# A change to a kernel

A Trainium2 kernel in raw Bass. Each change is traced through the code before it is run; then its result is given, and at the end why.

## The inputs

From the reference program:

~~~python
D_MODEL = 1024
BATCH = 1
SEQ = 4096
DEPTH = 1
CHUNK = 64
D_MIX = D_MODEL
SB_HEADS = 8
SB_HEAD_DIM = 64
SB_WIDTH = SB_HEADS * SB_HEAD_DIM
LRU_WIDTH = D_MIX - SB_WIDTH
LRU_BLOCKS = 8
LRU_BLOCK_W = LRU_WIDTH // LRU_BLOCKS
CONV_W = 4
RG_C = 8.0
Q_BLOCK = 128
N_GROUPS = 4
EXPERTS_PER_GROUP = 8
N_EXPERTS = N_GROUPS * EXPERTS_PER_GROUP
TOP_K_FINE = 2
D_EXPERT = 512
EPS = 1e-6
IN_COLS = 3 * SB_WIDTH + 2 * LRU_WIDTH
kernel_name = "hymba_stickbreak_rglru_hiermoe"
_drawn_inputs = setup_inputs
def setup_inputs(seed: int = 0) -> dict:
    key = jax.random.key(seed)
    ks = jax.random.split(key, 24)
    f32 = jnp.float32
    nrm = lambda k, shp, fan: jax.random.normal(k, shp, f32) * (fan ** -0.5)
    u_dec = jax.random.uniform(ks[10], (LRU_WIDTH,), f32, 0.9, 0.999)
    a0 = u_dec ** (1.0 / RG_C)
    lam = jnp.log(a0) - jnp.log1p(-a0)
    return {
        "x": jax.random.normal(ks[0], (BATCH, SEQ, D_MODEL), f32),
        "norm1_g": 1.0 + 0.05 * jax.random.normal(ks[1], (D_MODEL,), f32),
        "w_in": nrm(ks[2], (D_MODEL, IN_COLS), D_MODEL),
        "conv_w": nrm(ks[3], (CONV_W, LRU_WIDTH), CONV_W),
        "conv_b": 0.02 * jax.random.normal(ks[4], (LRU_WIDTH,), f32),
        "w_rgate": nrm(ks[5], (LRU_BLOCKS, LRU_BLOCK_W, LRU_BLOCK_W), LRU_BLOCK_W),
        "b_rgate": 0.02 * jax.random.normal(ks[6], (LRU_WIDTH,), f32),
        "w_igate": nrm(ks[7], (LRU_BLOCKS, LRU_BLOCK_W, LRU_BLOCK_W), LRU_BLOCK_W),
        "b_igate": 0.02 * jax.random.normal(ks[8], (LRU_WIDTH,), f32),
        "lam": lam,
        "sb_norm_g": 1.0 + 0.05 * jax.random.normal(ks[9], (SB_WIDTH,), f32),
        "lru_norm_g": 1.0 + 0.05 * jax.random.normal(ks[11], (LRU_WIDTH,), f32),
        "w_out": nrm(ks[12], (D_MIX, D_MODEL), D_MIX),
        "norm2_g": 1.0 + 0.05 * jax.random.normal(ks[13], (D_MODEL,), f32),
        "w_group": nrm(ks[14], (D_MODEL, N_GROUPS), D_MODEL),
        "b_group": 0.01 * jax.random.normal(ks[15], (N_GROUPS,), f32),
        "w_fine": nrm(ks[16], (D_MODEL, N_EXPERTS), D_MODEL),
        "b_fine": 0.01 * jax.random.normal(ks[17], (N_EXPERTS,), f32),
        "w_e_gate": nrm(ks[18], (N_EXPERTS, D_MODEL, D_EXPERT), D_MODEL),
        "w_e_up": nrm(ks[19], (N_EXPERTS, D_MODEL, D_EXPERT), D_MODEL),
        "w_e_down": nrm(ks[20], (N_EXPERTS, D_EXPERT, D_MODEL), D_EXPERT),
        "final_g": 1.0 + 0.05 * jax.random.normal(ks[21], (D_MODEL,), f32),
    }
def setup_inputs(seed=0):
    import zlib
    import numpy as np
    out = dict(_drawn_inputs(seed))
    spreads = {}
    factors = {'b_rgate': 6.326, 'b_igate': 5.089, 'b_group': 58.7, 'b_fine': 5.428}
    for name, (base, spread) in spreads.items():
        noise = np.random.default_rng([zlib.crc32(name.encode()), seed]).standard_normal(out[name].shape)
        drawn = base * np.exp(spread * noise) if base else spread * noise
        out[name] = __import__('jax').numpy.asarray(drawn.astype(out[name].dtype))
    for name, factor in factors.items():
        out[name] = (out[name] * factor).astype(out[name].dtype)
    return out
~~~

## The kernel

This version passes the check below. Parts that the changes do not touch are left out, as marked.

~~~python
from contextlib import ExitStack
import numpy as np
import concourse.bass as bass
from concourse import mybir
F32 = mybir.dt.float32
F32R = mybir.dt.float32r
BF16 = mybir.dt.bfloat16
I32 = mybir.dt.int32
U32 = mybir.dt.uint32
ALU = mybir.AluOpType
ACT = mybir.ActivationFunctionType
AX = mybir.AxisListType
P = 128
D = 1024
S = 4096
DC = D // P
# ... lines 17 to 31 left out
DE = 512
FC = DE // P
# ... lines 34 to 39 left out
PIECES = 4
# ... lines 41 to 55 left out
def hold(engine, k, semaphore, value):
    engine.wait_ge(semaphore, value)
    engine.sem_inc(k.passed, 1)
# ... lines 59 to 100 left out
class NormedGroups:
    def __init__(self, nc, k, io, sb, ps, sem, tag, normed=False):
# ... lines 103 to 107 left out
        self.hi = sb(tag + "u_hi", [P, DC, GT], F32R)
        self.lo = sb(tag + "u_lo", [P, DC, GT], F32R)
# ... lines 110 to 121 left out
    def load_after(self, sp, G):
        hold(sp, self.k, self.transposed, G * DC + DC)
# ... lines 124 to 155 left out
    def high(self, act, G, chunks=range(DC)):
        nc = self.nc
        for c in chunks:
            act.wait_ge(self.transposed, G * DC + c + 1)
            nc.scalar.activation(self.hi[:, c, :], self.tr[c % 2][:], ACT.Copy,
                                 scale=self.k.g_norm1[:, c:c + 1]).then_inc(self.hi_ready, 1)
    def low(self, dve, G, chunks=range(DC)):
        nc = self.nc
        for c in chunks:
            dve.wait_ge(self.hi_ready, G * DC + c + 1)
            nc.vector.scalar_tensor_tensor(self.lo[:, c, :], self.tr[c % 2][:], self.k.g_norm1[:, c:c + 1],
                                           f32(self.hi[:, c, :]), ALU.mult, ALU.subtract).then_inc(self.lo_ready, 1)
    def product(self, pe, G, bank, weights, col, chunks):
        nc = self.nc
        for c in chunks:
            pe.wait_ge(self.lo_ready, G * DC + c + 3)
            for n, (w, u) in enumerate(((weights.hi, self.hi), (weights.hi, self.lo), (weights.lo, self.hi))):
# ... lines 173 to 175 left out
    def leading_products(self, pe, G, banks, weights, cols, done):
        self.transpose(pe, G, 0)
        self.transpose(pe, G, 1)
        for c in range(DC):
            pe.wait_ge(weights.low_ready, c + 1)
# ... lines 181 to 186 left out
class SplitWeights:
    def __init__(self, nc, src, cols, sb, sem, tag, gain=None):
        self.nc, self.src, self.gain = nc, src, gain
        self.hi = sb(tag + "w_hi", [P, DC, cols], F32R)
        self.lo = sb(tag + "w_lo", [P, DC, cols], F32R)
        self.raw = sb(tag + "w_raw", [P, 2, cols])
        self.arrived = [sem(f"{tag}w_arrived{i}") for i in range(2)]
        self.high_ready = sem(tag + "w_high_ready")
        self.low_ready = sem(tag + "w_low_ready")
    def load(self, sp):
        for c in range(DC):
            if c >= 2:
                sp.wait_ge(self.low_ready, c - 1)
# ... lines 200 to 202 left out
    def high(self, act, chunks=range(DC)):
        for c in chunks:
            act.wait_ge(self.arrived[c % 2], 16 * (c // 2 + 1))
            self.nc.scalar.activation(self.hi[:, c, :], self.raw[:, c % 2, :], ACT.Copy,
                                      scale=self.factor(c)).then_inc(self.high_ready, 1)
    def low(self, dve, chunks=range(DC)):
        for c in chunks:
            dve.wait_ge(self.high_ready, c + 1)
            self.nc.vector.scalar_tensor_tensor(self.lo[:, c, :], self.raw[:, c % 2, :], self.factor(c),
                                                f32(self.hi[:, c, :]), ALU.mult, ALU.subtract).then_inc(self.low_ready, 1)
# ... lines 213 to 220 left out
def qkv(nc, k, io):
    with ExitStack() as outer:
        sb, ps, sem = alloc(nc, outer)
        weights = SplitWeights(nc, io.w_in[:, 0:3 * W_SB], 3 * W_SB, sb, sem, "qkv_")
        with ExitStack() as ctx:
# ... lines 226 to 248 left out
            def _(pe):
                with pe.Fori(0, NG) as G:
# ... lines 251 to 290 left out
            def _(act):
                ug.norm(act, 0)
                first_high(act, weights, ug)
                with act.Fori(0, NG - 1) as G:
# ... lines 295 to 316 left out
            def _(dve):
                nc.vector.memset(v[:], 0.0).then_inc(v_zeroed, 1)
                dve.wait_ge(v_zeroed, 1)
                dve.sem_inc(v_carried, NP)
                dve.sem_inc(ug.lo_ready, 2)
                dve.sem_inc(qk_low, 4)
                dve.sem_inc(dv_transposed, NP)
                dve.sem_inc(dv_staged, 2)
                ug.scale(dve, 0)
                first_low(dve, weights, ug)
                with dve.Fori(0, NG - 1) as G:
                    dve_group(dve, G, False)
                dve_group(dve, NG - 1, True)
            def store_qk(sp, G, m):
                dst_hi, dst_lo = (io.q_hi, io.q_lo) if m < 4 else (io.k_hi, io.k_lo)
                hold(sp, k, qk_low, G * 8 + m + 5)
# ... lines 333 to 335 left out
            def sp_group(sp, G, last):
# ... lines 337 to 340 left out
                for j in range(NP):
                    hold(sp, k, dv_staged, G * NP + j + 3)
# ... lines 343 to 347 left out
            def _(sp):
                for s in qk_stored:
                    sp.sem_inc(s, 32)
                for s in dv_stored:
                    sp.sem_inc(s, 16)
                ug.load(sp, 0)
                weights.load(sp)
                with sp.Fori(0, NG - 1) as G:
# ... lines 356 to 361 left out
def lru(nc, k, io):
    with ExitStack() as outer:
        sb, ps, sem = alloc(nc, outer)
        weights = SplitWeights(nc, io.w_in[:, 3 * W_SB:], 2 * W_LRU, sb, sem, "lru_")
# ... lines 366 to 368 left out
        with ExitStack() as ctx:
# ... lines 370 to 406 left out
            out_ready = sem("lru_out_ready")
# ... lines 408 to 413 left out
            def sp_stores(sp, G):
                for j in range(NL):
                    hold(sp, k, out_ready, G * NL + j + NL + 1)
# ... lines 417 to 419 left out
            def _(sp):
                for s in stored:
                    sp.sem_inc(s, 16)
# ... lines 423 to 431 left out
                with sp.Fori(1, NG - 1) as G:
# ... lines 433 to 439 left out
            def _(pe):
                pe.wait_ge(gates_loaded, 64)
                with pe.Fori(0, NG) as G:
# ... lines 443 to 456 left out
            def act_middle(act, G):
# ... lines 458 to 461 left out
                for j in range(NL):
                    act.wait_ge(g_done, G * NL + j + 1)
                    act.wait_ge(out_ready, G * NL + j + 1)
# ... lines 465 to 485 left out
            def _(act):
# ... lines 487 to 491 left out
                with act.Fori(1, NG - 1) as G:
# ... lines 493 to 518 left out
            def dve_tail(dve, G):
# ... lines 520 to 524 left out
                for j in range(NL):
                    dve.wait_ge(in_ready, G * NL + j + NL + 1)
                    dve.wait_ge(state_ready, G * NL + j + 1)
                    dve.wait_ge(out_ready, G * NL + j + 1)
                    nc.vector.tensor_tensor_scan(h[:, j, :], a[:, j, :], sq[:, j, :], state[:, j:j + 1],
                                                 ALU.mult, ALU.add).then_inc(h_ready, 1)
                for j in range(NL):
                    dve.wait_ge(h_ready, G * NL + j + NL + 1)
                    nc.vector.tensor_copy(state[:, j:j + 1], h[:, j, GT - 1:GT]).then_inc(state_ready, 1)
                    nc.vector.tensor_tensor(sq[:, j, :], h[:, j, :], gelu[:, j, :], ALU.mult).then_inc(out_ready, 1)
            def dve_slope(dve):
# ... lines 536 to 557 left out
                dve.sem_inc(slope_ready, 1)
            @block.vector
            def _(dve):
# ... lines 561 to 564 left out
                dve.sem_inc(x_carried, NL)
                dve.sem_inc(state_ready, NL)
                dve.sem_inc(ug.lo_ready, 2)
                dve.sem_inc(g_ready, NL)
                dve.sem_inc(out_ready, NL)
                dve.sem_inc(r_ready, 1)
                dve.sem_inc(i_ready, 1)
                dve.sem_inc(th_ready, NL)
                dve.sem_inc(h_ready, NL)
                dve.sem_inc(in_ready, NL)
                dve.sem_inc(ix_ready, NL)
# ... lines 576 to 578 left out
                with dve.Fori(1, NG - 1) as G:
# ... lines 580 to 587 left out
            def _(pool):
                nc.gpsimd.memset(gates[:], 0.0).then_inc(cleared, 1)
                with pool.Fori(0, NG) as G:
# ... lines 591 to 598 left out
def attention(nc, k, io):
# ... lines 600 to 604 left out
    with ExitStack() as ctx:
# ... lines 606 to 610 left out
        R = sb("att_R", [P, 3, 2, TT, GT])
# ... lines 612 to 644 left out
        def _(sp):
# ... lines 646 to 648 left out
            with sp.Fori(1, NP) as hp:
                for g in range(NG - 1, -1, -1):
                    hold(sp, k, av_done, 4 + (hp - 1) * K + 4 * (units.index((g, g)) + 1))
                    load_keys(sp, hp, g)
                    if g > 0:
                        hold(sp, k, av_done, 4 + (hp - 1) * K + 4 * (units.index((g, 0)) + 1))
# ... lines 655 to 712 left out
        def over_heads(engine, pair):
            for i in range(-SCORE_LEAD // 2, 0):
                pair(engine, 0, i, K)
            with engine.Fori(0, NP - 1) as hp:
# ... lines 717 to 763 left out
        def _(act):
            for s in stored:
                act.sem_inc(s, 16)
# ... lines 767 to 789 left out
        def _(dve):
            dve.sem_inc(stay_ready, 2)
            dve.sem_inc(scanned, 8)
            dve.sem_inc(av_done, 4)
            dve.sem_inc(out_copied, 2)
            for h in range(2):
                dve.sem_inc(rt_done[h], 12)
                dve.sem_inc(rt_copied[h], 1)
            over_heads(dve, dve_pair)
def mix(nc, k, io):
    with ExitStack() as outer:
        sb, ps, sem = alloc(nc, outer)
        weights = SplitWeights(nc, io.w_out, D, sb, sem, "mix_", gain=k.g_mix)
        with ExitStack() as ctx:
            sb, ps, sem = alloc(nc, ctx)
            RING = 4
# ... lines 806 to 809 left out
            hi = sb("mix_hi", [P, RING, DC, P], F32R)
            lo = sb("mix_lo", [P, RING, DC, P], F32R)
# ... lines 812 to 848 left out
            def groups(engine, group):
                group(engine, 0, True, False)
                with engine.Fori(1, NG - 1) as G:
# ... lines 852 to 858 left out
            def sp_group(sp, G, first, last):
                for t in range(RING):
                    T = G * RING + t
                    hold(sp, k, h_ready, T * 2 + 4)
                    if not last:
                        load(sp, G + 1, t)
                    hold(sp, k, u2_ready, T + 2)
# ... lines 866 to 868 left out
            def _(sp):
                for s in stored:
                    sp.sem_inc(s, 32)
# ... lines 872 to 906 left out
            def pe_group(pe, G, first, last):
                for t in range(RING):
# ... lines 909 to 918 left out
                    for half in range(2):
                        if not before:
                            pe.wait_ge(weights.low_ready, (half + 1) * DC // 2)
                        for n in range(2):
                            pe.wait_ge((half_ready, h_ready)[half], T * 2 + n + 1)
                            for c in range(half * NP, half * NP + NP):
                                for m, (a, w) in enumerate(((hi, weights.hi), (lo, weights.hi), (hi, weights.lo))):
# ... lines 926 to 940 left out
            def act_inputs(act, G, t):
# ... lines 942 to 944 left out
                nc.scalar.activation(hi[:, t, :, :], raw[:, t, :, :], ACT.Copy).then_inc(hi_ready, 1)
# ... lines 946 to 978 left out
            def dve_low(dve, G, t):
                T = G * RING + t
                dve.wait_ge(hi_ready, T + 1)
                nc.vector.tensor_tensor(lo[:, t, :, :], raw[:, t, :, :], f32(hi[:, t, :, :]), ALU.subtract).then_inc(lo_ready, 1)
            def dve_logits(dve, T):
                dve.wait_ge(logits_done, T + 3)
                nc.vector.tensor_tensor(k.logits[:, bass.ds(T * NR, NR)], logits[:], k.b_router[:], ALU.add).then_inc(logits_ready, 1)
            def dve_group(dve, G, first, last):
                for t in range(RING):
                    T = G * RING + t
                    dve.wait_ge(rms_ready, T + 2)
                    dve.wait_ge(h_ready, T * 2 + 2)
                    nc.vector.reciprocal(rinv[:], rms[:]).then_inc(rinv_ready, 1)
                    dve.wait_ge(rinv_ready, T + 2)
                    dve.wait_ge(x_loaded[t], G * 16 + 16)
                    dve.wait_ge(stored[t], G * 32 + 32)
                    for n in range(2):
                        cols = slice(n * GT, (n + 1) * GT)
                        dve.wait_ge(first_done, T * 2 + n + 1)
                        nc.vector.scalar_tensor_tensor(h[:, t, cols], half_out[0][n][:], rinv[:, 0:1], x[:, t, cols],
                                                       ALU.mult, ALU.add).then_inc(half_ready, 1)
                    if t < RING - 1:
                        dve_low(dve, G, t + 1)
                    elif not last:
                        dve_low(dve, G + 1, 0)
                    for n in range(2):
                        cols = slice(n * GT, (n + 1) * GT)
                        dve.wait_ge(second_done, T * 2 + n + 1 + 2 * RING)
                        dve.wait_ge(half_ready, T * 2 + n + 3)
                        nc.vector.scalar_tensor_tensor(h[:, t, cols], half_out[1][n][:], rinv[:, 1:2], h[:, t, cols],
                                                       ALU.mult, ALU.add).then_inc(h_ready, 1)
                    if not (first and t == 0):
                        dve_logits(dve, T - 1)
                    dve.wait_ge(rms2_ready, T + 2)
                    dve.wait_ge(u2_ready, T + 1)
                    nc.vector.reciprocal(rinv2[:], rms2[:]).then_inc(rinv2_ready, 1)
                    dve.wait_ge(rinv2_ready, T + 2)
                    nc.vector.scalar_tensor_tensor(u2[:, t, :], h[:, t, :], rinv2[:], g_norm2[:],
                                                   ALU.mult, ALU.mult).then_inc(u2_ready, 1)
            @block.vector
            def _(dve):
                for s, start in ((sums_done, 2), (sq2_ready, 2), (rms_ready, 1), (rinv_ready, 1), (second_done, 2 * RING),
                                 (half_ready, 2), (h_ready, 2), (squared, 1), (rms2_ready, 1), (rinv2_ready, 1),
                                 (u2_ready, 1), (u2_t_ready, 1), (logits_done, 2), (logits_ready, 1)):
                    dve.sem_inc(s, start)
                dve.wait_ge(params, 48)
                dve_low(dve, 0, 0)
                weights.low(dve)
                groups(dve, dve_group)
                dve_logits(dve, NT - 1)
class ExpertWeights:
    def __init__(self, nc, k, io, sb, sem):
        self.nc, self.k = nc, k
        self.src = [io.w_e_gate, io.w_e_up, io.w_e_down]
        self.chunks = [DC, DC, FC]
        self.raw = sb("ew_raw", [P, MATRICES, WM])
        self.hi = sb("ew_hi", [P, MATRICES, WM], F32R)
        self.lo = sb("ew_lo", [P, MATRICES, WM], F32R)
        self.loaded = [sem(f"ew_loaded{m}") for m in range(MATRICES)]
        self.high_ready = [sem(f"ew_high_ready{m}") for m in range(MATRICES)]
        self.low_ready = [sem(f"ew_low_ready{m}") for m in range(MATRICES)]
    def load(self, sp, e):
        for m in range(MATRICES):
            if not isinstance(e, int):
                hold(sp, self.k, self.low_ready[m], e * PIECES)
            elif e > 0:
                sp.wait_ge(self.low_ready[m], e * PIECES)
            one = self.src[m][bass.ds(e, 1)].rearrange("e (c p) n -> p (e c) n", p=P)
            sp.dma_start(self.raw[:, m, :].rearrange("p (c n) -> p c n", c=self.chunks[m]), one).then_inc(self.loaded[m], 16)
    def high(self, act, m, e):
        act.wait_ge(self.loaded[m], e * 16 + 16)
        for i in range(PIECES):
            cols = slice(i * WM // PIECES, (i + 1) * WM // PIECES)
            self.nc.scalar.activation(self.hi[:, m, cols], self.raw[:, m, cols], ACT.Copy).then_inc(self.high_ready[m], 1)
    def low(self, engine, m, e, pieces=range(PIECES)):
        for i in pieces:
            cols = slice(i * WM // PIECES, (i + 1) * WM // PIECES)
            engine.wait_ge(self.high_ready[m], e * PIECES + i + 1)
            engine.tensor_tensor(self.lo[:, m, cols], self.raw[:, m, cols], f32(self.hi[:, m, cols]),
# ... lines 1058 to 1064 stand in the diff
    with ExitStack() as ctx:
        sb, ps, sem = alloc(nc, ctx)
        NR = NGRP + NE
        iota_i = sb("rt_iota_i", [P, P], I32)
        iota = sb("rt_iota", [P, P])
        token_i, token_f = sb("rt_token_i", [P, NT], I32), sb("rt_token_f", [P, NT])
        small = lambda name, *shape: sb("rt_" + name, [P, NT, *shape])
        g_max, g_dist, g_exp, g_sum, g_prob = small("g_max"), small("g_dist", NGRP), small("g_exp", NGRP), small("g_sum"), small("g_prob")
        g_eq, g_cand, g_first, g_hot, g_pen = small("g_eq", NGRP), small("g_cand", NGRP), small("g_first"), small("g_hot", NGRP), small("g_pen", NGRP)
        fines = sb("rt_fines", [P, TOPK, NT * NE])
        fine = [fines[:, i, :].rearrange("p (t e) -> p t e", e=NE) for i in range(TOPK)]
        top, first = [small(f"top{i}") for i in range(TOPK)], [small(f"first{i}") for i in range(TOPK)]
        hots = sb("rt_hots", [P, TOPK, NT * NE])
        hot = [hots[:, i, :].rearrange("p (t e) -> p t e", e=NE) for i in range(TOPK)]
        eq, cand = small("eq", NE), small("cand", NE)
        dist, ratio, denom, share = small("dist"), small("ratio"), small("denom"), small("share")
        both = sb("rt_both", [P, NT * NE], BF16)
        seg = sb("rt_seg", [P, NE, NT])
        sums = sb("rt_sums", [P, 2, NE * NT])
        totals, upto = (sums[:, i, :].rearrange("p (e t) -> p e t", t=NT) for i in range(2))
        base = sb("rt_base", [P, NE, NT])
        slot_all, picked = eq, cand
        slot_f = small("slot_f")
        count_f, tiles_f, end_f, start_f, ones_e = (sb("rt_" + n, [P, NE]) for n in ("count_f", "tiles_f", "end_f", "start_f", "ones_e"))
        count_i = sb("rt_count_i", [P, NE], I32)
        tiles_i = sb("rt_tiles_i", [P, NE], I32)
        lane_i, row_i = (sb("rt_" + n, [P, NT], I32) for n in ("lane_i", "row_i"))
        lane_f, row_f = (sb("rt_" + n, [P, TOPK, NT]) for n in ("lane_f", "row_f"))
        BT = 8
        lane_hot = fines[:].rearrange("p b (t n) -> p b t n", t=BT)
        row_facts = [room[:].rearrange("p b n -> p (b n)")[:, 0:BT * 2 * WIDE].rearrange("p (t f n) -> p t f n", t=BT, f=2)
                     for room in (hots, sums)]
        later, token_code = small("later"), sb("rt_token_code", [P, TOPK, NT])
        weight = sb("rt_weight", [P, TOPK, NT])
        slot_i = sb("rt_slot_i", [P, NT], I32)
        code_i = sb("rt_code_i", [P, WIDE], I32)
        prefix = [ps(f"rt_prefix{i}", [P, GT]) for i in range(2)]
        total = [ps(f"rt_total{i}", [P, GT]) for i in range(2)]
        place = ps("rt_place", [P, 2 * WIDE])
        tables = ps("rt_tables", [1, 2 * P])
        met, tile_facts = sb("rt_met", [P, 2, NE]), sb("rt_tile_facts", [P, 2])
        facts_ready, tables_done = sem("rt_facts_ready"), sem("rt_tables_done")
        placed, hot_ready = sem("rt_placed"), sem("rt_hot_ready")
        iota_ready, step, g_exp_ready, ratio_ready = sem("rt_iota_ready"), sem("rt_step"), sem("rt_g_exp_ready"), sem("rt_ratio_ready")
        counted = sem("rt_counted")
        g_dist_ready, dist_ready, both_ready = sem("rt_g_dist_ready"), sem("rt_dist_ready"), sem("rt_both_ready")
        logits = k.logits[:].rearrange("p (t n) -> p t n", n=NR)
        weights = k.weights
        block = ctx.enter_context(nc.Block())
        def spread(ap, n):
            return ap.unsqueeze(2).to_broadcast([P, NT, n])
        def along(n):
            return iota[:, 0:n].unsqueeze(1).to_broadcast([P, NT, n])
        @block.gpsimd
        def _(pool):
            nc.gpsimd.iota(iota_i[:], pattern=[[1, P]], base=0, channel_multiplier=0)
            nc.gpsimd.iota(token_i[:], pattern=[[P, NT]], base=0, channel_multiplier=1)
            nc.gpsimd.memset(ones_e[:], 1.0)
            nc.gpsimd.memset(seg[:], 1.0).then_inc(iota_ready, 1)
            pool.wait_ge(iota_ready, 1)
            nc.gpsimd.memset(seg[:, :, 0:1], 0.0).then_inc(iota_ready, 1)
            for m in range(MATRICES):
                weights.low(pool, m, 0)
        @block.sync
        def _(sp):
            for e in range(2):
                weights.load(sp, e)
        @block.scalar
        def _(act):
            act.wait_ge(g_dist_ready, 1)
            nc.scalar.activation(g_exp[:], g_dist[:], ACT.Exp).then_inc(g_exp_ready, 1)
            act.wait_ge(dist_ready, 1)
            nc.scalar.activation(ratio[:], dist[:], ACT.Exp).then_inc(ratio_ready, 1)
            for m in range(MATRICES):
                weights.high(act, m, 0)
        @block.tensor
# ... lines 1141 to 1159 left out
        def _(dve):
# ... lines 1161 to 1165 left out
            def done(sem_ready):
                dve.sem_inc(sem_ready, 1)
# ... lines 1168 to 1265 left out
def experts(nc, k, io):
    with ExitStack() as ctx:
        sb, ps, sem = alloc(nc, ctx)
        weights = k.weights
        index = {use: sb(f"ex_index_{use}", [P, 1], I32) for use in ("x", "h", "first", "later")}
        acc, out, junk = sb("ex_acc", [P, D]), sb("ex_out", [P, D]), sb("ex_junk", [P, D])
        g_final = sb("ex_g_final", [P, D])
        total, rms, rinv = sb("ex_total", [P, 1]), sb("ex_rms", [P, 1]), sb("ex_rinv", [P, 1])
        xg = sb("ex_xg", [P, D])
        x_hi, x_lo = sb("ex_x_hi", [P, DC, P], F32R), sb("ex_x_lo", [P, DC, P], F32R)
        silu = sb("ex_silu", [P, DE])
        hidden = sb("ex_hidden", [P, DE])
        h_hi, h_lo = sb("ex_h_hi", [P, FC, P], F32R), sb("ex_h_lo", [P, FC, P], F32R)
        y = sb("ex_y", [P, D])
        gate, up = ps("ex_gate", [P, DE]), ps("ex_up", [P, DE])
        h_tr = [ps(f"ex_h_tr{i}", [P, GT])[:, 0:2 * P] for i in range(2)]
        x_tr = [ps(f"ex_x_tr{i}", [P, GT]) for i in range(2)]
        down = [ps(f"ex_down{i}", [P, GT]) for i in range(2)]
        index_ready, h_index_ready = sem("ex_index_ready"), sem("ex_h_index_ready")
        first_index_ready, out_free = sem("ex_first_index_ready"), sem("ex_out_free")
        gathered = k.x_gathered
        x_transposed = [sem(f"ex_x_transposed{i}") for i in range(2)]
        x_hi_ready = [sem(f"ex_x_hi_ready{i}") for i in range(2)]
        x_lo_ready = [sem(f"ex_x_lo_ready{i}") for i in range(2)]
        gate_done, up_done = sem("ex_gate_done"), sem("ex_up_done")
        silu_ready = sem("ex_silu_ready")
        hidden_ready = sem("ex_hidden_ready")
        h_transposed = [sem(f"ex_h_transposed{i}") for i in range(2)]
        h_hi_ready = [sem(f"ex_h_hi_ready{i}") for i in range(2)]
        h_lo_ready = sem("ex_h_lo_ready")
        down_done = [sem(f"ex_down_done{i}") for i in range(2)]
        y_ready = [sem(f"ex_y_ready{i}") for i in range(2)]
        h_gathered, h_scattered, out_scattered = k.h_gathered, k.h_scattered, k.out_scattered
        params = sem("ex_params")
        squared, rms_ready, rinv_ready, out_ready = (sem("ex_" + n) for n in ("squared", "rms_ready", "rinv_ready", "out_ready"))
        block = ctx.enter_context(nc.Block())
        def tiles(engine):
            return engine.value_load(k.tile_count[0:1, 0:1], min_val=NE, max_val=MAX_TILES)
        def expert(engine, T):
            return engine.value_load(k.tile_expert[0:1, bass.ds(T, 1)], min_val=0, max_val=NE - 1)
        def last_tile(engine, T):
            return engine.to_reg(engine.value_load(k.tile_last[0:1, bass.ds(T, 1)], min_val=0, max_val=1))
        @block.sync
        def _(sp):
            sp.dma_start(g_final[:], io.final_g.unsqueeze(0).partition_broadcast(P)).then_inc(params, 16)
            with sp.Fori(2, NE) as e:
                weights.load(sp, e)
        @block.gpsimd
        def _(pool):
            def x_index(T):
                nc.gpsimd.tensor_copy(index["x"][:], k.ids[:, 0, bass.ds(T, 1)]).then_inc(index_ready, 1)
            def gather_x():
                pool.indirect_dma_start(out=xg[:], out_offset=None, in_=io.u2,
                                        in_offset=bass.IndirectOffsetOnAxis(ap=index["x"][:], axis=0)).then_inc(gathered, 16)
            def h_index(T):
                nc.gpsimd.tensor_copy(index["h"][:], k.ids[:, 0, bass.ds(T, 1)]).then_inc(h_index_ready, 1)
            def gather_h():
                pool.indirect_dma_start(out=acc[:], out_offset=None, in_=io.h,
                                        in_offset=bass.IndirectOffsetOnAxis(ap=index["h"][:], axis=0)).then_inc(h_gathered, 16)
            def next_x(T):
                hold(pool, k, x_transposed[1], T)
                x_index(T)
                hold(pool, k, index_ready, T + 1)
                gather_x()
            def next_h(T):
                hold(pool, k, h_scattered, T * 16)
                h_index(T)
                hold(pool, k, h_index_ready, T + 1)
                gather_h()
            def free_out(T):
                if not isinstance(T, int):
                    hold(pool, k, out_scattered, T * 16)
                nc.gpsimd.tensor_copy(index["later"][:], k.ids[:, 2, bass.ds(T, 1)]).then_inc(out_free, 1)
            def scatter_first(T):
                for n in range(2):
                    hold(pool, k, y_ready[n], T + 2)
                nc.gpsimd.tensor_copy(index["first"][:], k.ids[:, 1, bass.ds(T, 1)]).then_inc(first_index_ready, 1)
                hold(pool, k, first_index_ready, T + 1)
# ... lines 1344 to 1351 stand in the diff
                next_x(T + 3)
                free_out(T)
                scatter_first(T)
                next_h(T + 1)
                scatter_later(T)
            x_index(0)
            pool.wait_ge(index_ready, 1)
            gather_x()
            h_index(0)
            pool.wait_ge(h_index_ready, 1)
            gather_h()
            next_x(1)
            next_x(2)
            middle(0)
            with pool.Fori(1, pool.value_load(k.tile_count[0:1, 1:2], min_val=NE - 2, max_val=MAX_TILES - 2)) as T:
                middle(T)
            T = pool.value_load(k.tile_count[0:1, 1:2], min_val=NE - 2, max_val=MAX_TILES - 2)
            free_out(T)
            scatter_first(T)
            next_h(T + 1)
            scatter_later(T)
            free_out(T + 1)
            scatter_first(T + 1)
            scatter_later(T + 1)
            hold(pool, k, h_scattered, T * 16 + 32)
            hold(pool, k, out_scattered, T * 16 + 32)
        def transpose_x(pe):
            for half in range(2):
                for c in range(4):
                    last = nc.tensor.transpose(x_tr[half][:, c * P:(c + 1) * P],
# ... lines 1382 to 1396 stand in the diff
            pe.wait_ge(hidden_ready, T)
            for half in range(2):
                for f in range(2 * half, 2 * half + 2):
                    last = nc.tensor.transpose(h_tr[half][:, (f % 2) * P:(f % 2 + 1) * P], hidden[:, f * P:(f + 1) * P],
# ... lines 1401 to 1414 stand in the diff
        def _(pe):
            pe.wait_ge(gathered, 16)
            transpose_x(pe)
            e = expert(pe, 0)
            gate_product(pe, 0, e)
            up_product(pe, e)
            pe.wait_ge(gathered, 32)
            transpose_x(pe)
            n = tiles(pe)
            with pe.Fori(1, n) as T:
                e = expert(pe, T)
                pe.wait_ge(silu_ready, T)
                gate_product(pe, T, e)
                transpose_hidden(pe, T)
                up_product(pe, e)
                pe.wait_ge(gathered, T * 16 + 32)
                transpose_x(pe)
                down_product(pe, T, expert(pe, T - 1))
            n = tiles(pe)
            transpose_hidden(pe, n)
            down_product(pe, n, expert(pe, n - 1))
        def x_high(act, T):
            for half in range(2):
                act.wait_ge(x_transposed[half], T + 1)
                nc.scalar.activation(x_hi[:, 4 * half:4 * half + 4, :], x_tr[half][:].rearrange("p (c n) -> p c n", c=4),
                                     ACT.Copy).then_inc(x_hi_ready[half], 1)
        def x_low(dve, T):
            for half in range(2):
                chunks = slice(4 * half, 4 * half + 4)
                dve.wait_ge(x_hi_ready[half], T + 1)
                nc.vector.tensor_tensor(x_lo[:, chunks, :], x_tr[half][:].rearrange("p (c n) -> p c n", c=4),
                                        f32(x_hi[:, chunks, :]), ALU.subtract).then_inc(x_lo_ready[half], 1)
        def hidden_high(act, T):
            act.wait_ge(down_done[1], T)
            for half in range(2):
                act.wait_ge(h_transposed[half], T)
                nc.scalar.activation(h_hi[:, 2 * half:2 * half + 2, :], h_tr[half].rearrange("p (f n) -> p f n", f=2),
                                     ACT.Copy).then_inc(h_hi_ready[half], 1)
        def hidden_low(dve, T):
            for half in range(2):
                dve.wait_ge(h_hi_ready[half], T)
                nc.vector.tensor_tensor(h_lo[:, 2 * half:2 * half + 2, :], h_tr[half].rearrange("p (f n) -> p f n", f=2),
                                        f32(h_hi[:, 2 * half:2 * half + 2, :]), ALU.subtract).then_inc(h_lo_ready, 1)
        def activate(act, T):
            act.wait_ge(gate_done, T + 1)
# ... lines 1460 to 1466 stand in the diff
            act.wait_ge(squared, T + 1)
            act.wait_ge(rinv_ready, T)
            nc.scalar.activation(rms[:], total[:], ACT.Sqrt, scale=1.0 / D, bias=k.eps[:]).then_inc(rms_ready, 1)
        @block.scalar
        def _(act):
            x_high(act, 0)
            e, last = expert(act, 0), last_tile(act, 0)
            with act.If_eq(last, 1):
                act.wait_ge(gate_done, 1)
                weights.high(act, 0, e + 1)
            act.wait_ge(up_done, 1)
            x_high(act, 1)
# ... lines 1479 to 1488 stand in the diff
                act.wait_ge(up_done, T + 1)
                x_high(act, T + 1)
                act.wait_ge(hidden_ready, T)
# ... lines 1492 to 1509 stand in the diff
                nc.vector.scalar_tensor_tensor(y[:, cols], down[n][:], k.slot_weight[:, bass.ds(T - 1, 1)], acc[:, cols],
                                               ALU.mult, ALU.add).then_inc(y_ready[n], 1)
        def normalize_results(dve, T):
            dve.wait_ge(rms_ready, T + 1)
            dve.wait_ge(out_ready, T)
            nc.vector.reciprocal(rinv[:], rms[:]).then_inc(rinv_ready, 1)
            dve.wait_ge(rinv_ready, T + 1)
            dve.wait_ge(out_free, T)
            nc.vector.scalar_tensor_tensor(out[:], y[:], rinv[:], g_final[:], ALU.mult, ALU.mult).then_inc(out_ready, 1)
        @block.vector
        def _(dve):
            for n in range(2):
# ... lines 1522 to 1528 stand in the diff
            with dve.If_eq(last, 1):
                weights.low(dve, 0, e + 1)
            x_low(dve, 1)
# ... lines 1532 to 1557 stand in the diff
        k.weights = ExpertWeights(nc, k, io, sb, sem)
        route(nc, k, io)
        experts(nc, k, io)
class Names:
    pass
def build(nc, io):
    scratch = lambda name, shape, dt=F32: nc.dram_tensor("s_" + name, shape, dt, kind="Internal").ap()
    io.q_hi, io.q_lo = scratch("q_hi", [W_SB, S]), scratch("q_lo", [W_SB, S])
    io.k_hi, io.k_lo = scratch("k_hi", [W_SB, S]), scratch("k_lo", [W_SB, S])
    io.dv = scratch("dv", [S, W_SB])
    io.mix_t = scratch("mix_t", [D, S])
    io.h = scratch("h", [S, D])
    io.u2 = scratch("u2", [S, D])
    with ExitStack() as ctx:
        sb, ps, sem = alloc(nc, ctx)
        k = Names()
        k.passed = sem("passed")
        k.x_gathered = sem("x_gathered")
        k.h_gathered = sem("h_gathered")
        k.h_scattered = sem("h_scattered")
        k.out_scattered = sem("out_scattered")
        k.ident, k.ident_r, k.ident_bf = sb("ident", [P, P]), sb("ident_r", [P, P], F32R), sb("ident_bf", [P, P], BF16)
        k.before, k.ones_bf, k.ones = sb("before", [P, P], BF16), sb("ones_bf", [P, P], BF16), sb("ones", [P, 1])
        k.mask = sb("mask", [P, P], BF16)
        k.g_norm1, k.g_mix = sb("g_norm1", [P, DC]), sb("g_mix", [P, DC])
        k.conv_b, k.conv_w = sb("conv_b", [P, NL]), sb("conv_w", [P, CONV, NL])
        k.b_r, k.b_i, k.lam = sb("b_r", [P, NL]), sb("b_i", [P, NL]), sb("lam", [P, NL])
        k.b_router = sb("b_router", [P, NGRP + NE])
        k.v_last = sb("v_last", [P, NP * NT])
        k.eps = sb("eps", [P, 1])
        k.rinv = sb("rinv", [P, NT])
        constants(nc, k, io)
        for stage in (qkv, lru, attention):
            stage(nc, k, io)
        k.logits = sb("logits", [P, NT * (NGRP + NE)])
        k.slot_weight = sb("slot_weight", [P, WIDE])
        k.tile_expert, k.tile_last = sb("tile_expert", [1, WIDE], I32), sb("tile_last", [1, WIDE], I32)
        k.ids = sb("ids", [P, 3, WIDE], I32)
        k.tile_count = sb("tile_count", [1, 2], I32)
        for stage in (mix, routed_experts):
            stage(nc, k, io)
INPUTS = ["x", "norm1_g", "w_in", "conv_w", "conv_b", "w_rgate", "b_rgate", "w_igate", "b_igate", "lam",
          "sb_norm_g", "lru_norm_g", "w_out", "norm2_g", "w_group", "b_group", "w_fine", "b_fine",
          "w_e_gate", "w_e_up", "w_e_down", "final_g"]
def kernel(**inputs):
    import concourse.bacc as bacc
    from concourse.bass_utils import run_bass_kernel_spmd
    nc = bacc.Bacc("TRN2", target_bir_lowering=False, num_devices=1)
    io, arrays = Names(), {}
    batch = inputs["x"].shape[0]
    for name in INPUTS:
        a = np.ascontiguousarray(inputs[name])
        if name == "x":
            a = a.reshape(batch * S, D)
        arrays["in_" + name] = a
        ap = nc.dram_tensor("in_" + name, a.shape, mybir.dt.from_np(a.dtype), kind="ExternalInput").ap()
        io.__dict__[name] = ap
    io.out = nc.dram_tensor("out", (batch * S, D), F32, kind="ExternalOutput").ap()
    build(nc, io)
    result = run_bass_kernel_spmd(nc, [arrays], core_ids=[0])
    return result.results[0]["out"].reshape(batch, S, D)
~~~

## The check

Each version is built for the chip and then run in the instruction-level simulator with its race detector on. The run must end, and the outputs must be finite and agree with the reference within bounds. A version can fail by a data race, a semaphore race, a deadlock, NaN or inf, wrong values, a read of memory that it has not written, or a refusal by the build. The simulator fills memory that was never written with NaN and refuses most reads of bytes that still belong to an earlier tile. The race detector takes semaphore waits and drains, with what follows from them, as order. Queue order serves between TensorE's matmuls and transposes, except in the row-tile case below; on another engine it does not order a compute instruction's write after an earlier compute instruction's read, whatever the distance. It also counts as data races, when nothing orders them, two engines on one PSUM bank and 32-partition quadrant, reads included; two matmuls from different row tiles of one tiling mode into one bank and quadrant; and two Pool instructions in which different Q7 cores both read or both write the same 16 partitions, the cores being counted from each operand's start partition. A wait on an engine's compute instruction covers its earlier compute instructions. Most reads of SBUF or PSUM bytes last written under another tensor's name are refused, padding included.

## Change 1, to the kernel above

~~~diff
--- before.py
+++ after.py
@@ -1058,7 +1058,7 @@
                                  ALU.subtract).then_inc(self.low_ready[m], 1)
     def passes(self, a_hi, a_lo, m, chunks, col):
         row = WM // self.chunks[m]
-        for a, w in ((a_hi, self.hi), (a_hi, self.lo), (a_lo, self.hi)):
+        for a, w in ((a_hi, self.hi), (a_lo, self.hi), (a_hi, self.lo)):
             for c in chunks:
                 yield a, a[:, c, :], w[:, m, c * row + col:c * row + col + GT]
 def route(nc, k, io):
@@ -1344,8 +1344,8 @@
                 pool.indirect_dma_start(out=io.h, out_offset=bass.IndirectOffsetOnAxis(ap=index["first"][:], axis=0),
                                         in_=y[:], in_offset=None, bounds_check=S - 1, oob_is_err=False).then_inc(h_scattered, 16)
             def scatter_later(T):
-                hold(pool, k, out_free, T + 1)
-                hold(pool, k, out_ready, T + 2)
+                hold(pool, k, out_free, T + 2)
+                hold(pool, k, out_ready, T + 3)
                 pool.indirect_dma_start(out=io.out, out_offset=bass.IndirectOffsetOnAxis(ap=index["later"][:], axis=0),
                                         in_=out[:], in_offset=None, bounds_check=S - 1, oob_is_err=False).then_inc(out_scattered, 16)
             def middle(T):
@@ -1382,15 +1382,19 @@
                                                xg[:, (4 * half + c) * P:(4 * half + c + 1) * P], k.ident[:])
                 last.then_inc(x_transposed[half], 1)
         def gate_product(pe, T, e):
-            pe.wait_ge(weights.low_ready[0], e * PIECES + PIECES)
+            pe.wait_ge(weights.high_ready[0], e * PIECES + PIECES)
             for n, (a, x, w) in enumerate(weights.passes(x_hi, x_lo, 0, range(DC), 0)):
-                if n % 4 == 0:
+                if n % 4 == 0 and n < 2 * DC:
                     pe.wait_ge((x_lo_ready if a is x_lo else x_hi_ready)[n // 4 % 2], T + 1)
+                if n == 2 * DC:
+                    pe.wait_ge(weights.low_ready[0], e * PIECES + PIECES)
                 last = nc.tensor.matmul(gate[:], x, w, start=(n == 0), stop=(n == 3 * DC - 1))
             last.then_inc(gate_done, 1)
         def up_product(pe, e):
-            pe.wait_ge(weights.low_ready[1], e * PIECES + PIECES)
+            pe.wait_ge(weights.high_ready[1], e * PIECES + PIECES)
             for n, (a, x, w) in enumerate(weights.passes(x_hi, x_lo, 1, range(DC), 0)):
+                if n == 2 * DC:
+                    pe.wait_ge(weights.low_ready[1], e * PIECES + PIECES)
                 last = nc.tensor.matmul(up[:], x, w, start=(n == 0), stop=(n == 3 * DC - 1))
             last.then_inc(up_done, 1)
         def transpose_hidden(pe, T):
@@ -1401,14 +1405,16 @@
                                                k.ident[:])
                 last.then_inc(h_transposed[half], 1)
         def down_product(pe, T, e):
-            pe.wait_ge(weights.low_ready[2], e * PIECES + PIECES)
+            pe.wait_ge(weights.high_ready[2], e * PIECES + PIECES)
             for n in range(2):
                 pe.wait_ge(y_ready[n], T)
                 for i, (a, h, w) in enumerate(weights.passes(h_hi, h_lo, 2, range(FC), n * GT)):
                     if n == 0 and i in (0, 2):
                         pe.wait_ge(h_hi_ready[i // 2], T)
+                    if n == 0 and i == FC:
+                        pe.wait_ge(h_lo_ready, T * 2)
                     if n == 0 and i == 2 * FC:
-                        pe.wait_ge(h_lo_ready, T * 2)
+                        pe.wait_ge(weights.low_ready[2], e * PIECES + PIECES)
                     last = nc.tensor.matmul(down[n][:], h, w, start=(i == 0), stop=(i == 3 * FC - 1))
                 last.then_inc(down_done[n], 1)
         @block.tensor
@@ -1460,7 +1466,7 @@
             nc.scalar.activation(silu[:], gate[:], ACT.Silu).then_inc(silu_ready, 1)
         def square_results(act, T):
             for half in range(2):
-                act.wait_ge(y_ready[half], T + 1)
+                act.wait_ge(y_ready[half], T)
             act.wait_ge(squared, T)
             act.wait_ge(rms_ready, T)
             nc.scalar.activation(junk[:], y[:], ACT.Square, accum_out=total[:]).then_inc(squared, 1)
@@ -1479,10 +1485,12 @@
             activate(act, 0)
             with act.If_eq(last, 1):
                 weights.high(act, 1, e + 1)
-            with act.Fori(1, tiles(act)) as T:
+            def act_tile(T, finish):
                 e, last = expert(act, T), last_tile(act, T)
                 e_before, last_before = expert(act, T - 1), last_tile(act, T - 1)
                 hidden_high(act, T)
+                if finish:
+                    square_results(act, T)
                 with act.If_eq(last, 1):
                     act.wait_ge(gate_done, T + 1)
                     weights.high(act, 0, e + 1)
@@ -1492,18 +1500,23 @@
                 activate(act, T)
                 with act.If_eq(last, 1):
                     weights.high(act, 1, e + 1)
-                square_results(act, T)
                 with act.If_eq(last_before, 1):
+                    act.wait_ge(down_done[1], T + 1)
                     weights.high(act, 2, e_before + 1)
+            act_tile(1, False)
+            with act.Fori(2, tiles(act)) as T:
+                act_tile(T, True)
             n = tiles(act)
             hidden_high(act, n)
             square_results(act, n)
+            square_results(act, n + 1)
         def multiply(dve, T):
             dve.wait_ge(silu_ready, T + 1)
             dve.wait_ge(up_done, T + 1)
             nc.vector.tensor_tensor(hidden[:], silu[:], up[:], ALU.mult).then_inc(hidden_ready, 1)
         def add_results(dve, T):
             dve.wait_ge(h_gathered, T * 16)
+            dve.wait_ge(out_ready, T + 1)
             for n in range(2):
                 cols = slice(n * GT, (n + 1) * GT)
                 dve.wait_ge(down_done[n], T + 1)
@@ -1522,7 +1535,8 @@
                 dve.sem_inc(down_done[n], 1)
                 dve.sem_inc(y_ready[n], 1)
             for s in (squared, rms_ready, rinv_ready, out_ready):
-                dve.sem_inc(s, 1)
+                dve.sem_inc(s, 2)
+            dve.sem_inc(out_free, 1)
             dve.wait_ge(params, 16)
             x_low(dve, 0)
             e, last = expert(dve, 0), last_tile(dve, 0)
@@ -1532,26 +1546,31 @@
             multiply(dve, 0)
             with dve.If_eq(last, 1):
                 weights.low(dve, 1, e + 1)
-            with dve.Fori(1, tiles(dve)) as T:
+            def dve_tile(T, finish):
                 e, last = expert(dve, T), last_tile(dve, T)
                 e_before, last_before = expert(dve, T - 1), last_tile(dve, T - 1)
                 hidden_low(dve, T)
+                if finish:
+                    normalize_results(dve, T)
                 with dve.If_eq(last, 1):
                     weights.low(dve, 0, e + 1)
                 x_low(dve, T + 1)
                 for half in range(2):
                     dve.wait_ge(h_transposed[half], T)
                 multiply(dve, T)
+                add_results(dve, T)
                 with dve.If_eq(last, 1):
                     weights.low(dve, 1, e + 1)
-                add_results(dve, T)
-                normalize_results(dve, T)
                 with dve.If_eq(last_before, 1):
                     weights.low(dve, 2, e_before + 1)
+            dve_tile(1, False)
+            with dve.Fori(2, tiles(dve)) as T:
+                dve_tile(T, True)
             n = tiles(dve)
             hidden_low(dve, n)
+            normalize_results(dve, n)
             add_results(dve, n)
-            normalize_results(dve, n)
+            normalize_results(dve, n + 1)
 def routed_experts(nc, k, io):
     with ExitStack() as ctx:
         sb, ps, sem = alloc(nc, ctx)
~~~

### Trace

1. Hunks in order.
- `passes`: the order becomes hi·hi, lo·hi, hi·lo.
- `scatter_later`: the waits on `out_free` and `out_ready` each go up by one.
- `gate_product`, `up_product`, `down_product`: they open on `high_ready[m]`, and `low_ready[m]` is awaited before the third pass.
- `square_results`: the `y_ready` wait drops from T + 1 to T.
- Scalar loop: trip 1 is peeled, `square_results(T)` moves after `hidden_high`, a `down_done[1]` wait guards `weights.high(2)`, and a final `square_results(n + 1)` is added.
- `add_results`: a new wait, `out_ready` >= T + 1.
- Vector: initial increments of 2 for four semaphores and 1 for `out_free`; `normalize_results` is deferred by one tile.

2. Numbering. Old tile T used `add_results(T)` for data tile T - 1, with `down_done` seeded 1 and `y_ready` seeded 1. After `add_results(T)`, `y_ready[n]` = T + 1. New `square_results(T)` runs in trip T and handles the result of `add_results(T - 1)`, for which `y_ready` = T. The changed wait matches. Calls run T = 2..n + 1, that is n calls for n tiles.

3. `squared` is seeded 2. Call T = 2 waits `squared` >= 2 (seed), increments to 3, and waits T + 1 = 3. `rms_ready` >= 2 is the seed; after the call it is 3. `rinv_ready` >= 2 is the seed. Call 3 waits `squared` 3, `rms_ready` 3, `rinv_ready` 3, and the last is reached after normalize(2). Normalize(2) waits `rms_ready` >= 3 and `out_ready` >= 2 (seed), makes `rinv_ready` 3, waits 3, then waits `out_free` >= 2 and makes `out_ready` 3. The counts agree.

4. `out_free`: seeded 1 by Vector, and `free_out(0)` makes it 2. Normalize(2) needs 2, so one `free_out`. Normalize(3) needs 3, so `free_out(1)`, which holds `out_scattered` >= 16, meaning scatter 0 has landed. `scatter_later(0)` waits `out_free` 2 and `out_ready` 3; normalize(2) makes it 3. Can different increments meet one wait? The seed comes from Vector and the others from Pool. Before Vector's seed, `free_out(0)` gives 1, and both are needed for 2. For `free_out(1)` to come, Pool must pass `scatter_later(0)`, which needs `out_free` 2 and `out_ready` 3, hence the seed. So at wait >= 2 both increments are required, with no ambiguity.

5. The other seeds follow the same test. `squared` >= 2 on Scalar needs the Vector seed; Scalar's own increments follow it. `out_ready` is only incremented by Vector. `rms_ready` >= 3 needs the seed of 2 plus one Scalar increment, itself after `rms_ready` >= 2. `rinv_ready` is Vector's alone. Seeds via `sem_inc` stand at the head of the Vector queue. `h_hi_ready`, `h_lo_ready` and `hidden_ready` are unchanged.

6. The y buffer: `add_results(T)` writes `y`. Readers of the previous y are scatter_first, `square_results` and normalize. `add_results` waits `h_gathered` >= T * 16; gather T - 1 comes from `next_h`, which holds `h_scattered` >= (T - 1) * 16, so scatter_first of T - 2 has landed. The Square read: `out_ready` >= T + 1, for T = 2 equal to 3, set by normalize(2), which waited `rms_ready` 3, which came after Square. For T = 1 the seed 2 holds. Normalize(2)'s own read of `y` completes at `out_ready` 3, which is awaited. Closed by `dve.wait_ge(out_ready, T + 1)`.

7. The scatter chain: `scatter_first(T)` holds `y_ready` >= T + 2, which is after add_results(T + 1). `middle(0)`: scatter_first(0) after add(1), `next_h(1)`, then scatter_later(0) needs `out_ready` 3, normalize(2), which lies in Vector trip 2. Is there a cycle? Vector trip 2: `hidden_low(2)`, normalize(2), `x_low(3)`. Pool blocked in scatter_later(0) cannot issue next_x(4) of middle(1). Before middle(0), x tiles 1 and 2 are gathered, and middle(0)'s `next_x(3)` precedes. `next_x(3)` holds `x_transposed[1]` >= 3, so PE must transpose x tile 2 at PE trip 1. That needs `gathered` >= 48 (tiles 0, 1, 2), already issued by `next_x(2)`, which holds `x_transposed[1]` >= 2.

8. PE trip 1: gate(1), transpose_hidden(1) waits `hidden_ready` 1, up(1), gathered 48, transpose_x of tile 2, down_product(1). `down` needs `y_ready` >= 1, the seed. Trip 2: gate(2) waits `silu_ready` 2 and x_lo 3; transpose_hidden(2); up; gathered >= 64, which is next_x(3), issued in middle(0) first. Fine. Normalize(2) needs Scalar square(2) after `hidden_high(2)`, which waits `down_done[1]` >= 2 (down 1) and `h_transposed` 2, from PE trip 2 after gate(2). gate(2) needs x_low(2), in Vector trip 1. hidden_ready 2 comes from Vector `multiply(1)` in trip 1. No cycle. Trip 3's PE needs `gathered` 80, from next_x(4) in middle(1), after scatter_later(0), after normalize(2): reached in trip 2. Closed.

9. Vector trip T: `hidden_low(T)`, normalize(T) before `x_low(T + 1)`. normalize(T) waits for `out_free` T, that is free_out(T - 2), which needs scatter_later(T - 3), which needs out_ready T from normalize(T - 1). In middle(T - 2), `next_x(T + 1)` precedes free_out and needs `x_transposed[1]` >= T + 1, i.e. PE transposes x tile T in trip T - 1. That comes before PE trip T. Fine. Next in trip T, `add_results(T)` needs `h_gathered` T * 16: next_h(T - 1) in middle(T - 2), after scatter_first(T - 2), with `y_ready` T from add(T - 1). Good.

10. The weight hunks. Vector trip T with last: `weights.low(0, e + 1)` overwrites lo[0] after `hidden_low(T)`. Is PE's gate(T), which reads lo[0], ended? `low` waits `high_ready[0]`, and Scalar's high(0) waits `gate_done` T + 1. Closed. low(1): high(1) follows `activate`, after `up_done` T + 1. Closed. low(2, e_before + 1): high(2) now waits `down_done[1]` >= T + 1, after down(T), with seed 1 plus T. Closed. PE's down(T) needs y_ready[n] >= T, from add(T - 1), and `h_lo_ready`. So Scalar waits on PE trip T's down, which also needs x tile T + 1 gathered (next_x(T + 1)), issued in middle(T - 2) before scatter_later. No cycle.

11. Does raw survive? Pieces of `raw[m]` are read by high then low; SP reload holds `low_ready`. `low` of expert e occurs once high finishes, unchanged. hi[0] overwritten by high while Vector's low still reads the old hi? high(e + 1) waits `loaded`, and the load of e + 1 waits `low_ready[m]` >= (e + 1 - 0) * PIECES for e + 1 >= 2, after low(e). For e + 1 = 1, `load(sp, 1)` waits 4. Closed.

12. PE reads hi after `high_ready[0]` = e * 4 + 4; a fresh lo then waits. Does `high_ready` exceed because of later experts? The next high waits `gate_done`. Fine. With `n < 2 * DC`: hi pass n = 0, 4 wait halves 0, 1 of x_hi; n = 8, 12 wait `n // 4 % 2` = 0, 1 of x_lo. Third pass uses waited x_hi. `up` relies on gate's waits. Down: i = 0, 2 wait h_hi; i = FC = 4 waits h_lo; i = 8 waits low. Good.

13. PSUM banks: `x_low(T + 1)` reads x_tr; PE's next transpose_x overwrites after gate's x_lo wait. `down` bank: down(T) writes after y_ready T. `gate` bank: gate(T) after silu T. `h_tr`: transpose_hidden(T + 1) after hidden_ready T + 1, multiply(T), which follows hidden_low(T) on Vector but does that completion cover? "A wait covers earlier ones". Scalar's hidden_high(T) is covered through h_hi_ready. Closed. `up` bank: multiply(T) reads it; up(T + 1) follows transpose_hidden's `hidden_ready` T + 1.

14. h_hi/h_lo: hidden_high(T + 1) waits `down_done[1]` T + 1; good. h_lo written after that. `silu`: activate(T) overwrites silu that multiply(T - 1) read: printed `act.wait_ge(hidden_ready, T)`. `total`, overwritten by Square(T + 1), was read by Sqrt(T): `rms_ready` >= T + 1. `rms` overwritten after `rinv_ready`. `rinv` overwritten after `out_ready` T.

15. Tail. Vector: hidden_low(n), normalize(n), add(n) waits out_ready n + 1, set by normalize(n). Then normalize(n + 1) waits `out_free` n + 1: seed plus free_out(0..n - 1). With Pool T = n - 2 after the loop, free_out(T + 1) is n - 1: total n + 1. scatter_later(n - 1) waits `out_ready` n + 2, set by normalize(n + 1). But free_out(n - 1) is after scatter_later(n - 2), needing `out_ready` n + 1 from normalize(n). No cycle. Scalar: hidden_high(n), square(n), square(n + 1), with `y_ready` n + 1 from add(n).

16. Python forms: `act_tile(1, False)` gives integer T; `expert(act, 0)` uses `bass.ds(0, 1)`, as `expert(act, 0)` does already. In trip 1, e is a register value, and `weights.high` takes it as before. The value loads happen on the same engine; `tiles(act)` >= 32 lets Fori(2, n) run. Register pressure from peeled values cannot be settled from the printed lines.

17. Wait on `y` writes inside add: n = 0 and 1 increments to separate semaphores; Square waits both halves. Normalize reads y via `rms_ready`, which covers both through Scalar. `free_out(T)` overwrites index later after `out_scattered` T * 16. `weights.low(1)` now follows add_results: gate(T + 1) does not need low 1, and down(T) needs low 2 of e from an earlier trip: down(T) uses expert(T - 1), whose low(2) came at the end of the trip after its predecessor's last tile. With consecutive single-tile experts, trip T uses e_before, written at trip T - 1's end. In time. Trip 1 uses expert 0, loaded in `route`.

18. Could Vector's add(T) block PE? add waits `down_done` T + 1, down(T); PE's up(T) precedes it and needs low(1) of expert(T), written in trip T - 1 when last. Before add(T) by program order. Closed.

19. Weighing: no fault is found. The riskiest access is the overwrite of `y` in `add_results` while the deferred Square and normalize read it; `dve.wait_ge(out_ready, T + 1)` closes it. Residual doubt lies in build registers and unprinted lines. The forecast is a pass.

Verdict before the run: it passes the check (chance of passing: 83 in 100).

### Result

The version passed the check. It also gave the right result on a Trainium2 chip.

## Why change 1 passed

A near version failed with a data race:

~~~text
RaceCondition: Single-core race (core 0)
WRITE(ex_y) without proper synchronization with prior op READ(ex_y) which is DVE instruction #2313, but this WRITE is only synchronized with DVE instructions through #2312.
[cut]
~~~

From that version to this one:

~~~diff
--- before.py
+++ after.py
@@ -1345,6 +1345,6 @@
                                         in_=y[:], in_offset=None, bounds_check=S - 1, oob_is_err=False).then_inc(h_scattered, 16)
             def scatter_later(T):
-                hold(pool, k, out_free, T + 1)
-                hold(pool, k, out_ready, T + 2)
+                hold(pool, k, out_free, T + 2)
+                hold(pool, k, out_ready, T + 3)
                 pool.indirect_dma_start(out=io.out, out_offset=bass.IndirectOffsetOnAxis(ap=index["later"][:], axis=0),
                                         in_=out[:], in_offset=None, bounds_check=S - 1, oob_is_err=False).then_inc(out_scattered, 16)
@@ -1467,5 +1467,5 @@
         def square_results(act, T):
             for half in range(2):
-                act.wait_ge(y_ready[half], T + 1)
+                act.wait_ge(y_ready[half], T)
             act.wait_ge(squared, T)
             act.wait_ge(rms_ready, T)
@@ -1491,5 +1491,5 @@
                 hidden_high(act, T)
                 if finish:
-                    square_results(act, T - 1)
+                    square_results(act, T)
                 with act.If_eq(last, 1):
                     act.wait_ge(gate_done, T + 1)
@@ -1509,6 +1509,6 @@
             n = tiles(act)
             hidden_high(act, n)
-            square_results(act, n - 1)
             square_results(act, n)
+            square_results(act, n + 1)
         def multiply(dve, T):
             dve.wait_ge(silu_ready, T + 1)
@@ -1517,4 +1517,5 @@
         def add_results(dve, T):
             dve.wait_ge(h_gathered, T * 16)
+            dve.wait_ge(out_ready, T + 1)
             for n in range(2):
                 cols = slice(n * GT, (n + 1) * GT)
@@ -1535,5 +1536,6 @@
                 dve.sem_inc(y_ready[n], 1)
             for s in (squared, rms_ready, rinv_ready, out_ready):
-                dve.sem_inc(s, 1)
+                dve.sem_inc(s, 2)
+            dve.sem_inc(out_free, 1)
             dve.wait_ge(params, 16)
             x_low(dve, 0)
@@ -1550,5 +1552,5 @@
                 hidden_low(dve, T)
                 if finish:
-                    normalize_results(dve, T - 1)
+                    normalize_results(dve, T)
                 with dve.If_eq(last, 1):
                     weights.low(dve, 0, e + 1)
@@ -1567,7 +1569,7 @@
             n = tiles(dve)
             hidden_low(dve, n)
-            normalize_results(dve, n - 1)
+            normalize_results(dve, n)
             add_results(dve, n)
-            normalize_results(dve, n)
+            normalize_results(dve, n + 1)
 def routed_experts(nc, k, io):
     with ExitStack() as ctx:
~~~

The riskiest place is `y`. Each trip from T = 2 on now runs `normalize_results(dve, T)`, which reads `y`, and later `add_results(dve, T)`, which overwrites it, both on Vector. The check states the rule: queue order outside TensorE does not order a write after an earlier read.

The kernel before change 1 normalized before the next trip's `hidden_low`. That function's `h_lo_ready` increment, awaited by `down_product` before `down_done`, covered the read. With normalization after `hidden_low`, the cover is gone: `down_done[n]` for trip T depends on no later Vector instruction. `h_gathered` follows the first scatter, which waits on `y_ready` and Pool's own `first_index_ready`, not on this normalization.

The near version lacked the new wait in `add_results`. Its message has READ(ex_y) at DVE #2313 and the write ordered only through #2312. The read is normalization's `scalar_tensor_tensor`, the only Vector read of `y`, and the write is in `add_results`, its only writer; #2312 is likely the `reciprocal` before the read, which `rinv_ready` covers.

`dve.wait_ge(out_ready, T + 1)` closes it. `out_ready` is seeded 2 and `normalize_results(2)` makes it 3, just what `add_results(2)` awaits. In trip 1 the seed meets the wait, and no earlier `y` exists. That normalization also waits on `rms_ready`, so Scalar's Square read of `y` is covered too.

The trace in hindsight. The forecast was right. Step 6 decided it: it found `y` overwritten while Square and normalization still read it, and closed this with `dve.wait_ge(out_ready, T + 1)`, recounted as 3 for T = 2. Step 16 left register pressure open; the build and the run settle that. Step 15 took the second entry of `tile_count` as n - 2, which printed bounds suggest but left-out lines write.

To carry over. When a read is moved later on an engine's queue, past the instruction whose semaphore used to cover it, look for a new wait between that read and the next overwrite of its buffer on the same engine, and recount seeds and thresholds together.
